# A change to a kernel

A Trainium2 kernel in raw Bass. Each change is traced through the code before it is run; then its result is given, and at the end why.

## The inputs

From the reference program:

~~~python
D_MODEL = 1024
BATCH = 1
SEQ = 512
DEPTH = 1
HEAD_DIM = 128
N_HEADS = D_MODEL // HEAD_DIM
GDN_HEADS = N_HEADS // 2
NSA_HEADS = N_HEADS - GDN_HEADS
GDN_WIDTH = GDN_HEADS * HEAD_DIM
NSA_WIDTH = NSA_HEADS * HEAD_DIM
GDN_CONV = 4
GDN_CHUNK = 64
CMP_BLOCK = 32
CMP_STRIDE = 16
SEL_BLOCK = 64
N_SELECT = 16
WINDOW = 512
Q_BLOCK = 128
D_FF = 2816
FFN_CONV = 3
N_GATES = 3
IN_SPLITS = (GDN_WIDTH, GDN_WIDTH, GDN_WIDTH, GDN_WIDTH, GDN_HEADS, GDN_HEADS,
             NSA_WIDTH, HEAD_DIM, HEAD_DIM, HEAD_DIM, HEAD_DIM, HEAD_DIM, HEAD_DIM,
             N_GATES * NSA_HEADS)
N_IN = 4 * GDN_WIDTH + 2 * GDN_HEADS + NSA_WIDTH + 6 * HEAD_DIM + N_GATES * NSA_HEADS
EPS = 1e-6
NEG_INF = -1e30
FORCE_BONUS = 1e4
CHUNK = 64
N_META = 16
META_PAD = (CHUNK - N_META % CHUNK) % CHUNK
RMS_EPS = 1e-6
GLA_HEADS = 4
GLA_DK = D_MODEL // 8
GLA_DV = D_MODEL // 4
GLA_GATE_RANK = 16
GLA_GATE_NORM = 16.0
GLA_QK = GLA_HEADS * GLA_DK
GLA_VW = GLA_HEADS * GLA_DV
def setup_inputs(seed=0):
    out = dict(first_inputs(seed))
    for name, value in second_inputs(seed + 1).items():
        if name != "x":
            out[name + "_2"] = value
    return out
def setup_inputs(seed=0):
    import zlib
    import numpy as np
    out = dict(_drawn_inputs(seed))
    spreads = {}
    factors = {'norm1_w': 4.274,
     'gdn_out_norm_w': 5.154,
     'nsa_q_norm_w': 8.0,
     'nsa_k_norm_cmp': 29.367,
     'nsa_k_norm_slc': 8.0,
     'nsa_k_norm_win': 8.0,
     'cmp_k_pos': 8.0,
     'cmp_v_pos': 61.259,
     'norm2_w': 3.692,
     'ffn_conv_b': 3.82,
     'gla_b_gate_2': 2.83,
     'gla_norm_w_2': 98.561,
     'ssd_d_2': 200.0,
     'ssd_norm_w_2': 182.304,
     'ln_final_w_2': 22.825,
     'ln_mix_w_2': 3.583,
     'ssd_conv_b_2': 32.753,
     'ln_ffn_w_2': 64.0}
    for name, (base, spread) in spreads.items():
        noise = np.random.default_rng([zlib.crc32(name.encode()), seed]).standard_normal(out[name].shape)
        drawn = base * np.exp(spread * noise) if base else spread * noise
        out[name] = __import__('jax').numpy.asarray(drawn.astype(out[name].dtype))
    for name, factor in factors.items():
        out[name] = (out[name] * factor).astype(out[name].dtype)
    return out
~~~

## The kernel

This version passes the check below. Parts that the changes do not touch are left out, as marked.

~~~python
import concourse.bass as bass
from concourse import mybir
from contextlib import ExitStack
F32 = mybir.dt.float32
R32 = mybir.dt.float32r
U32 = mybir.dt.uint32
B16 = mybir.dt.bfloat16
ALU = mybir.AluOpType
ACT = mybir.ActivationFunctionType
AX = mybir.AxisListType
M, A_, S_ = ALU.mult, ALU.add, ALU.subtract
NEG = -1e30
EPS = 1e-6
class Mark:
    def __init__(self, name, sem, base):
        self.name, self.sem, self.base = name, sem, base
class Line:
    def __init__(self, e):
        self.e, self.met, self.sent, self.end = e, {}, {}, None
    def wait_ge(self, mark, v):
        v += mark.base
        if v > self.met.get(mark.sem.name, 0):
            self.e.wait_ge(mark.sem, v)
            self.met[mark.sem.name] = v
    def then_inc(self, ins, mark):
        ins.then_inc(mark.sem, 1)
        self.sent[mark.name] = self.sent.get(mark.name, 0) + 1
        self.end = (mark, self.sent[mark.name])
    def settle(self):
        self.wait_ge(*self.end)
CHAINS = [
    [("ada_w", 2), ("w1", 24), ("at_s", 48), ("kV_mm", 3), ("ff", 68), ("qk_mm", 12), ("glo_mm", 2), ("vt_mm", 16),
     ("gk_t", 4), ("up_mm", 8), ("dt_mm", 1), ("x_mm", 48), ("gb_mm", 8), ("usk", 12), ("us", 8), ("w2", 8),
     ("wq_mm", 16), ("u_t", 128), ("v_mm", 63), ("vd", 8)],
    [("ada", 22), ("G_mm", 5), ("vm_mm", 4), ("gkd_mm", 4), ("t_mm", 16), ("ijw_mm", 3)],
    [("cmp_h", 4), ("tm_mm", 5), ("g0_mm", 26), ("co_mm", 4), ("gS0_mm", 4), ("dt_c", 2), ("dt_e", 1), ("z_mm", 32),
     ("ab_mm", 96)],
    [("u_mm", 15), ("at_t", 48), ("go_mm", 4), ("gat_mm", 4), ("tM_mm", 4)],
    [("u_all", 15), ("g1_mm", 26), ("wS_mm", 3), ("ga_mm", 16), ("tB_mm", 4)],
    [("me_mm", 1), ("cmp2", 2), ("dc_mm", 2), ("g2_mm", 26), ("go_all", 4), ("gS_mm", 16), ("tBm_mm", 4)],
    [("at_pv", 16), ("go_mm2", 8), ("ss_mm", 32)],
    [("g3_mm", 26), ("gsq_mm", 4), ("cb_mm", 4)],
    [("gall", 4), ("sg_mm", 16)],
    [("scv", 1), ("st_sq", 40)],
    [("hi", 32), ("sco", 16), ("ge_u", 128)],
    [("sc_end", 9), ("wex", 4), ("ph", 64)],
    [("cvs", 12), ("dc_a", 4), ("at_ex", 48), ("c_o", 4), ("fs", 22), ("qk_a", 4), ("vt", 16), ("ga", 16), ("pj_x",
     48), ("gbs", 8), ("mh", 8), ("stg", 96)],
    [("hid", 2), ("me_a", 2), ("g0_sc", 5), ("go_sq", 4), ("fhi", 22), ("gln", 2), ("ge", 8), ("oh", 8), ("dt_x",
     3), ("pj_z", 32)],
    [("me_sq", 1), ("u_sq", 15), ("at_pt", 48), ("go_rt", 4), ("ge_x", 4), ("cv2s", 24)],
    [("u_sr", 5), ("g1_sc", 5), ("go_hi", 4), ("gk_x", 4), ("pj_t", 16)],
    [("w1a", 10), ("g0_ex", 1), ("g2_sc", 5), ("go_c", 8), ("pj_tM", 4)],
    [("at_hi", 16), ("gsq", 8), ("pj_tB", 4)],
    [("g1_ex", 1), ("g3_sc", 5), ("grt", 4), ("pj_tBm", 4)],
    [("g2_ex", 1), ("g3_ex", 1), ("sga", 16)],
    [("ve", 1261), ("fin", 8)],
    [("ada_sum", 22), ("go_rc", 4), ("r1", 8), ("fc", 44), ("qk_v", 8), ("glo", 2), ("G", 5), ("vm", 4), ("om", 8), ("up", 8), ("raw0", 2), ("dt_v", 2), ("ctm", 8), ("gm", 8), ("r2", 8), ("pq", 16), ("seld", 8),
     ("gw", 64), ("fr", 8)],
    [("mods", 1), ("nq", 32), ("wdf", 4), ("pl", 64)],
    [("h", 32), ("wsel", 4)],
    [("ve_end", 9), ("ijw", 3)],
    [("w1v", 2), ("blk", 2), ("u_rc", 5), ("at_mx", 48), ("state", 3), ("go_lo", 4), ("fg", 22), ("gcum", 1),
     ("gkn", 4), ("ol", 8), ("cv2", 24), ("ml", 8), ("ab", 96)],
    [("cv", 12), ("tm", 5), ("at_p", 48), ("c_vn", 3), ("flo", 22), ("ge_d", 4), ("dt_av", 1), ("xe", 32)],
    [("u_fin", 15), ("at_lo", 16), ("go_m", 4), ("rd", 16), ("gk_d", 4), ("ss", 32)],
    [("me_v", 2), ("kc", 2), ("me_h", 1), ("g0_dv", 21), ("ge_n", 4), ("pj_cb", 4)],
    [("dc_v", 3), ("g1_dv", 21), ("gk_c", 4), ("xd", 32)],
    [("g2_dv", 21), ("gkd", 4), ("yi", 16)],
    [("g3_dv", 21), ("gS0", 4), ("yp", 16)],
    [("g2_rd", 1), ("g3_rd", 1), ("gat", 4), ("yv", 16)],
    [("gS", 28), ("mrc", 4)],
    [("grc", 4), ("dgd", 4)],
    [("grs", 4), ("yl", 16)],
]
class Sems:
    def __init__(self, nc, ctx):
        self.made = {}
        for row in CHAINS:
            sem, base = ctx.enter_context(nc.semaphore(row[0][0])), 0
            for name, n in row:
                self.made[name] = Mark(name, sem, base)
                base += n
        self.nc, self.ctx = nc, ctx
    def __call__(self, name):
        if name not in self.made:
            self.made[name] = Mark(name, self.ctx.enter_context(self.nc.semaphore(name)), 0)
        return self.made[name]
def weave(*gens):
    gens = [[g, n, 0.0] for g, n in gens]
    while gens:
        for x in list(gens):
            x[2] += x[1]
            while x[2] >= 1:
                x[2] -= 1
                if next(x[0], 0) == 0:
                    gens.remove(x)
                    break
                yield
def together(*gens):
    for _ in weave(*gens):
        pass
def in_turn(*gens):
    alive = list(gens)
    while alive:
        for x in list(alive):
            if next(x, 0) == 0:
                alive.remove(x)
            yield
def ts(e, out, a, s1, op0, s2=None, op1=None):
    if op1 is None:
        return e.tensor_scalar(out, a, s1, None, op0)
    return e.tensor_scalar(out, a, s1, s2, op0, op1)
def stt(e, out, a, x, b, op0, op1):
    return e.scalar_tensor_tensor(out=out, in0=a, scalar=x, in1=b, op0=op0, op1=op1)
def bc(ap, n):
    a = ap.unsqueeze(2)
    return a.to_broadcast([a.shape[0], a.shape[1], n])
def rep(ap, n):
    a = ap.unsqueeze(1)
    return a.to_broadcast([a.shape[0], n, a.shape[2]])
def flat(ap):
    return ap.rearrange("p a b -> p (a b)")
def quad(ap):
    return ap.rearrange("p (a b) -> p a b", a=4)
CONST = {}
GT = 128
ND = 512 - GT
def const_array():
    import numpy as np
    CONST.clear()
    p = np.arange(128)[:, None]
    i = np.arange(128)[None, :]
    ch = (p // 64) == (i // 64)
    parts = [("ident", p == i), ("ones", np.ones((128, 128))), ("upper", p <= i),
             ("cum64", ch & (p <= i)), ("same64", ch)]
    for l in range(7):
        s = 1 << l
# ... lines 139 to 151 left out
    for name, a in parts:
        CONST[name] = (off, a.shape[1])
        off += a.shape[1]
    return np.concatenate([a.astype(np.float32) for _, a in parts], axis=1)
# ... lines 156 to 213 left out
def _build(nc, D, ctx):
    s = Sems(nc, ctx)
    def sb(name, shape, dt=F32, c=ctx):
        return c.enter_context(nc.sbuf_tensor(name, shape, dt))
    cst = sb("cst", [128, D["consts"].shape[1]])
    C = {k: cst[:, o:o + n] for k, (o, n) in CONST.items()}
    cols = sb("cols", [128, D["cols"].shape[1]])
# ... lines 221 to 250 left out
    def norm_bufs(i, c):
        return ([sb(f"nt{j}_{i}", [128, 512], F32, c) for j in range(2)],
                [sb(f"nq{j}_{i}", [128, 512], F32, c) for j in range(3)],
# ... lines 254 to 259 left out
    with ExitStack() as ar:
# ... lines 261 to 281 left out
        with ExitStack() as a2:
# ... lines 283 to 286 left out
            PC = sb("PC", [32, 128], F32, a2)
# ... lines 288 to 303 left out
    with ExitStack() as ar:
        oT = sb("oT", [128, 8, 512], F32, ar)
        qk = sb("qk", [128, 8, 512], F32, ar)
        with ExitStack() as am:
# ... lines 308 to 312 left out
            msk = sb("msk", [128, 1024], U32, am)
# ... lines 314 to 316 left out
            ggs = [sb(f"ggs{j}", [128, 512], F32, am) for j in range(2)]
            km = sb("km", [128, 4, 16], F32, am)
            Gm = sb("Gm", [128, 4, 16], F32, am)
            kdm = sb("kdm", [128, 16], F32, am)
            kdmt = sb("kdmt", [16, 128], F32, am)
            glg = [sb(f"glg{j}", [128, 8], F32, am) for j in range(2)]
            glr = sb("glr", [128, 4], F32, am)
        with ExitStack() as a2:
            oh = sb("oh", [128, 8, 512], R32, a2)
            ol = sb("ol", [128, 8, 512], R32, a2)
            og = sb("og", [128, 8, 512], F32, a2)
    lt, ltm = flat(oT[:, 0:4, :]), oT[:, 4, 0:64]
    g2w = oT[0:16, 5, :]
    glo = flat(oT[:, 6:8, :])[0:16, 0:528]
    ya = qk
    with ExitStack() as ar:
        def a_set(j, c):
            return {n_: sb(f"{n_}{j}", shp, F32, c) for n_, shp in
                    (("xsg", [128, 4, 512]), ("CTm", [128, 2, 512]), ("Bt", [128, 4, 128]), ("cb", [128, 4, 128]),
                     ("yz", [128, 4, 512]))}
        with ExitStack() as a2:
            sets = [a_set(0, a2)]
            yst = [sb(f"yst{j}", [128, 2, 512], R32, a2) for j in range(2)]
            sets.append(a_set(1, a2))
            dtt = sb("dtt", [128, 5, 32], F32, a2)
            av = sb("av", [128, 5, 32], F32, a2)
            ac = sb("ac", [128, 5, 32], F32, a2)
            nac = sb("nac", [128, 4, 32], F32, a2)
            te = sb("te", [128, 9, 32], F32, a2)
            eal = sb("eal", [128, 8, 32], F32, a2)
            eac = sb("eac", [128, 4, 32], F32, a2)
            Bm = sb("Bm", [16, 128], F32, a2)
            cm = sb("cm", [128, 5, 16], F32, a2)
            ms = sb("ms", [128, 48], F32, a2)
            SS = [sb(f"SS{j}", [128, 512], F32, a2) for j in range(2)]
            xd = sb("xd", [128, 512], F32, a2)
            xe = [sb(f"xe{j}", [128, 512], F32, a2) for j in range(2)]
            sg = sb("sgm", [128, 8, 128], F32, a2)
            zt = sb("zt", [128, 512], F32, a2)
            yt = sb("yt", [128, 512], F32, a2)
            dg = sb("dg", [128, 4, 128], F32, a2)
            raw = [sb(f"raw{j}", [128, 532], F32, a2) for j in range(2)]
            cvo = [sb(f"cvo{j}", [128, 528], F32, a2) for j in range(2)]
            BTg = sb("BTg", [128, 528], F32, a2)
            CTg = sb("CTg", [128, 528], F32, a2)
        gsb = sb("gsb", [128, 8, 512], F32, ar)
        with ExitStack() as a2:
            y23 = [sb(f"y23_{j}", [128, 2, 512], R32, a2) for j in range(2)]
        x2 = sb("x2", [128, 8, 512], F32, ar)
        ysl = [sb(f"ysl{j}", [128, 2, 512], R32, ar) for j in range(3)]
        ya2 = sb("ya2", [128, 8, 512], F32, ar)
        mt = [sb(f"mt{j}", [128, 512], F32, ar) for j in range(3)]
        nb[3] = norm_bufs(3, ar)
        sb("up_to_raw", [128, 1532], F32, ar)
        ysl = [sb(f"ysl{j}", [128, 2, 512], R32, ar) for j in range(3, 6)] + ysl
    dtx, al2, xsm = xd[:, 0:160], flat(sg[:, :, :])[:, 0:256], flat(dg[:, :, :])[0:16, :]
    with ExitStack() as ar:
        sb("choice_lists", [128, 8192], F32, ar)
        pqT = sb("pqT", [128, 16, 512], F32, ar)
        sall = sb("sall", [128, 4, 16, 128], F32, ar)
    IN_SALL = {0: 0, 1: 1, 2: 3, 3: 2}
    gsel = sb("gsel", [128, 2, 128], U32)
    with ExitStack() as ar:
        s_ = sb("s_", [128, 16, 128], F32, ar)
        sr = sb("sr", [128, 256], F32, ar)
        top = sb("top", [128, 16, 16], F32, ar)
        tix = sb("tix", [128, 16, 16], U32, ar)
        sel = sb("sel", [128, 3, 128], F32, ar)
        red8 = sb("red8", [128, 2, 8], F32, ar)
        tops = [top, cols[:, 0:256].rearrange("p (n k) -> p n k", n=16), top, top]
        tixs = [tix, cst[:, 256:512].bitcast(U32).rearrange("p (n k) -> p n k", n=16), tix, tix]
        Ah = [sb(f"Ah{j}", [128, 4, 128], F32, ar) for j in range(2)]
        Bh = [sb(f"Bh{j}", [128, 4, 128], F32, ar) for j in range(2)]
        ub = [sb(f"ub{j}", [128, 1024], F32, ar) for j in range(2)]
        stage = [sb(f"stage{j}", [128, 128, 64], F32, ar) for j in range(2)]
        gst = [sb(f"gst{j}", [128, ND], F32, ar) for j in range(2)]
        dot = sb("dot", [128, 128], F32, ar)
    by_h8 = lambda ap: ap.rearrange("p (h k) -> p h k", h=8)
# ... lines 395 to 401 stand in the diff
    eq = flat(s_[:, 0:8, :]).bitcast(B16).rearrange("p (a n) -> p a n", a=16)
    place = cst[:, CONST["lvl0"][0]:CONST["lvl0"][0] + 1024].bitcast(B16).rearrange("p (a n) -> p a n", a=16)
    with ExitStack() as ar:
        gv = [sb(f"gv{j}", [128, 2, ND], F32, ar) for j in range(3)]
        wv = [sb(f"wv{j}", [128, 6, 2, 64], F32, ar) for j in range(3)]
        sb("past_choice", [128, 656], F32, ar)
        sb("ub_kept", [128, 2048], F32, ar)
        ph = [sb(f"ph{j}", [128, 2, ND], R32, ar) for j in range(2)]
        pl = [sb(f"pl{j}", [128, 2, ND], R32, ar) for j in range(2)]
        with ExitStack() as a2:
            ub += [sb(f"ub{j}", [128, 1024], F32, a2) for j in range(2, 6)]
        ub += [flat(s_[:, 8 * j:8 * j + 8, :]) for j in range(2)]
        x3 = sb("x3", [128, 8, 512], F32, ar)
        acc = sb("acc", [128, 1024], F32, ar)
        gwt = sb("gwt", [128, 128], F32, ar)
        fin = sb("fin", [128, 8, 512], F32, ar)
        sb("past_rows", [128, 2048], F32, ar)
        nb[4] = norm_bufs(4, ar)
    plan = _plan()
    SLOT = {(n, i): k for k, (n, i, _, _) in enumerate(plan)}
    PART = {}
    for k, e in enumerate(plan):
        if e[3]:
            PART[k] = len(PART)
    WHOLE = {q: k for k, q in PART.items()}
    freed, used = {}, {}
    def load(y, k):
        name, i, n, parts = plan[k]
        if k >= 4:
            if k - 4 in PART:
                y.wait_ge(s("parts"), PART[k - 4] + 1)
            else:
                y.wait_ge(*freed[k - 4])
        y.e.dma_start(ring[k % 4][:, 0:n], D[name][i][:, 0:n]).then_inc(s(f"ring{k % 4}").sem, 16)
    def loads(y, name, lo, hi):
        for i in range(lo, hi):
            load(y, SLOT[name, i] + 4)
    def high(a, q):
        k = WHOLE[q]
        n = plan[k][2]
        a.wait_ge(s(f"ring{k % 4}"), 16 * (k // 4 + 1))
        if q >= 2:
            a.wait_ge(*used[q - 2])
        a.then_inc(a.e.activation(wh[q % 2][:, 0:n], ring[k % 4][:, 0:n], ACT.Copy), s("whi"))
    def low(v, q):
        k = WHOLE[q]
        n = plan[k][2]
        v.wait_ge(s("whi"), q + 1)
        v.then_inc(v.e.tensor_tensor(wl[q % 2][:, 0:n], ring[k % 4][:, 0:n], wh[q % 2][:, 0:n].bitcast(F32), S_),
                   s("parts"))
    def next_high(a, name, i):
        if PART[SLOT[name, i]] + 2 < len(PART):
            high(a, PART[SLOT[name, i]] + 2)
    def next_low(v, name, i):
        if PART[SLOT[name, i]] + 2 < len(PART):
            low(v, PART[SLOT[name, i]] + 2)
    def take(p, name, i):
        k = SLOT[name, i]
        if k in PART:
            p.wait_ge(s("parts"), PART[k] + 1)
            return wh[PART[k] % 2], wl[PART[k] % 2]
        p.wait_ge(s(f"ring{k % 4}"), 16 * (k // 4 + 1))
        return ring[k % 4]
    def gone(name, i, sem, v):
        k = SLOT[name, i]
        if k in PART:
            used[PART[k]] = (sem, v)
        else:
            freed[k] = (sem, v)
    def end_sc(a):
        a.then_inc(a.e.activation(dots[:, 0:1], C["ones"][:, 0:1], ACT.Copy), s("sc_end"))
    def end_ve(v):
        v.then_inc(v.e.memset(dots[:, 1:2], 0.0), s("ve_end"))
    def arrive(line, k):
        line.wait_ge(s("sc_end"), k)
        line.wait_ge(s("ve_end"), k)
    def mm(p, out, pairs, start=True, stop=True, check=True):
        for i, (l, r) in enumerate(pairs):
            ins = p.e.matmul(out, l, r, start=start and i == 0, stop=stop and i == len(pairs) - 1,
                             skip_group_check=not check)
        return ins
    def mm3(p, out, pairs, start=True, stop=True, check=True):
        each = []
        for (ah, al), (bh, bl) in pairs:
            each += [(ah, bh), (ah, bl), (al, bh)]
        return mm(p, out, each, start, stop, check)
    def tr(p, out, in_):
        k = in_.shape[0]
# ... lines 490 to 523 left out
    def run(g):
        for _ in g:
# ... lines 526 to 531 left out
    def on_all_rows(p, out, r):
        for j in range(4):
            ins = p.e.matmul(out[:, 128 * j:128 * j + 128], r[:, j:j + 1].to_broadcast([128, 128]), ident, start=j == 0,
# ... lines 535 to 603 left out
    def norm_ve(v, i, src, wcol, shift=None, out=None):
# ... lines 605 to 614 left out
        for k in range(8):
            if out is not None:
                v.then_inc(stt(v.e, out[:, k, :], src[:, k, :], wcol[:, k:k + 1], bank[6][:, :], M, M), s("fin"))
# ... lines 618 to 707 left out
    def units_pe(p, x):
# ... lines 709 to 711 left out
        for j in range(lo, hi):
            T, c = unit[j][0].shape[1], 4 * (j - lo)
# ... lines 714 to 719 left out
    def units_all(p, x):
        lo, hi = UNITS[x]
        p.wait_ge(s("u_sr"), x + 1)
        for j in range(lo, hi):
            T, c = unit[j][0].shape[1], 4 * (j - lo)
# ... lines 725 to 728 left out
            else:
                ins = p.e.matmul(bank[4 + j % 3][:, 0:T], ur[0:T, c:c + 1].to_broadcast([T, 128]), ident[0:T, 0:T],
                                 start=True, stop=True)
            p.then_inc(ins, s("u_all"))
    def units_square(a, x):
        for j in range(*UNITS[x]):
# ... lines 735 to 737 left out
            a.then_inc(a.e.activation(rs[j % 4][:, 0:src.shape[1]], src, ACT.Square), s("u_sq"))
    def units_at(x):
        lo, hi = UNITS[x]
        T = unit[lo][0].shape[1]
        return (slice(0, 128), slice(0, 4 * (hi - lo)), unit[lo][1]) if T == 512 else (slice(0, T), slice(0, 1), unit[lo][1])
    def units_root(a, x):
        r, c, _ = units_at(x)
# ... lines 745 to 754 left out
    def units_scale(v, x):
        for j in range(*UNITS[x]):
            src, _, fac = unit[j]
            v.wait_ge(s("u_all"), j + 1)
            v.then_inc(stt(v.e, src, src, fac, bank[4 + j % 3][:, 0:src.shape[1]], M, M), s("u_fin"))
# ... lines 760 to 784 left out
        v.then_inc(v.e.tensor_tensor(blk[:, 0:16, :], src[:, :, 0:31], bc(pos[:, 0:16], 31), A_), s("ve"))
# ... lines 786 to 861 left out
    def win1_pe(p):
        for n in dense(p, "win1", 0, 24, 2, 8, hk, h_ready(0), lambda n: bank[n % 3][:, :],
# ... lines 864 to 877 left out
            for x, at in enumerate((8, 12, 17, 19, 22)):
                if n == at:
# ... lines 880 to 882 left out
                if n == at + 2:
# ... lines 884 to 1052 left out
    def lane_pe(p, j):
        t = chunk(j)
        for _ in range(j):
            yield
        for i, what in enumerate(LANE):
# ... lines 1058 to 1063 left out
            elif what == "g":
                ins = four(p, ps, lambda h: [(sm["g"][:, j, h:h + 1].to_broadcast([128, 128]), C["upper"])])
            elif what == "beta":
                ins = four(p, ps, lambda h: [(sm["beta"][:, j, h:h + 1].to_broadcast([128, 128]), ident)])
# ... lines 1068 to 1085 left out
    def lane_sc(a, j):
# ... lines 1087 to 1092 left out
        for _ in range(j):
# ... lines 1094 to 1115 left out
    def lane_ve(v, j):
        t, dv = chunk(j), s(f"g{j}_dv")
        ps = quad(bank[j][:, :])
        tt = v.e.tensor_tensor
        AT, XT, Y, X = t["AT"][:, :, :], t["XT"][:, :, :], t["Y"][:, :, :], t["X"]
        for _ in range(j):
# ... lines 1122 to 1153 left out
    CHAIN_AT = {x: n for n, x in enumerate(CHAIN) if x}
    def chain_pe(p):
        lanes_read(p)
        for at in CHAIN:
            yield
            if at is None:
                continue
            what, mt = at
# ... lines 1162 to 1204 left out
    def chain_sc(a):
        for n in range(len(CHAIN)):
# ... lines 1207 to 1209 left out
            for mt in range(4):
                t, at = chunk(mt), CHAIN_AT["norm", mt]
# ... lines 1212 to 1216 left out
                if n == at + 1:
# ... lines 1218 to 1222 left out
    def chain_ve(v):
        tt = v.e.tensor_tensor
        for n, step in enumerate(CHAIN):
# ... lines 1226 to 1228 left out
            for mt in range(4):
                t, at = chunk(mt), CHAIN_AT["norm", mt]
# ... lines 1231 to 1245 left out
                if n == at:
# ... lines 1247 to 1277 left out
    def attn_pe(p):
        for n in range(51):
# ... lines 1280 to 1304 left out
            if n >= 5 and n % 3 == 2:
# ... lines 1306 to 1313 left out
                pairs = [(vcmp[0:31, :], PC[0:31, 0:128])]
                pairs += [(tm[:, j, 128 * b:128 * b + 128], PT[b][:, 128 * j:128 * j + 128])
                          for b in range(2) for j in range(mt + 1)]
                p.then_inc(mm(p, pm[:, 128:256], pairs, check=False), s("at_pv"))
# ... lines 1318 to 1358 left out
                v.then_inc(v.e.tensor_reduce(s4[:, 0:1], ps[:, 0:span_of(n)], AX.X, ALU.max), s("ve"))
# ... lines 1360 to 1595 left out
    def gla_in_ve(v):
# ... lines 1597 to 1603 left out
                v.then_inc(v.e.tensor_copy(km[:, n - 4, :], ps[:, 0:16]), s("ve"))
# ... lines 1605 to 1609 left out
        for x in range(2):
            v.wait_ge(s("glo_mm"), x + 1)
            v.wait_ge(s("xsp"), 16)
# ... lines 1613 to 1634 left out
    def logs_sc(a):
        a.wait_ge(s("xsp"), 16)
# ... lines 1637 to 1677 left out
    def gprep_ve(v, h):
        tt = v.e.tensor_tensor
# ... lines 1680 to 1691 left out
        v.then_inc(v.e.tensor_copy(glg[h % 2][:, :].unsqueeze(2), by8(eG)[:, :, 63:64]), s("ve"))
        v.settle()
        v.then_inc(tt(by8(eN), Gh3[:, :, 63:64].to_broadcast([128, 8, 64]), Gh3, S_), s("ge_d"))
# ... lines 1695 to 2138 left out
        tt = v.e.tensor_tensor
# ... lines 2140 to 2168 left out
        tt = v.e.tensor_tensor
# ... lines 2170 to 2191 left out
            v.then_inc(v.e.tensor_copy(flat(ac[:, :, :]), bank[3][:, 0:160]), s("ve"))
# ... lines 2193 to 2202 left out
            v.then_inc(v.e.tensor_copy(te[:, 8, :], x[:, 4, :]), s("ve"))
    def scan_pe(p, t, o):
# ... lines 2205 to 2223 left out
        elif o == 0:
# ... lines 2225 to 2230 left out
            for q in range(2):
                for h in range(4):
                    hx = 8 * g + 4 * q + h
                    ins = mm(p, bank[3 + q][:, 128 * h:128 * h + 128],
                             [(av[:, j, hx:hx + 1].to_broadcast([128, 128]), C["cum64"])], start=h == 0, check=False)
# ... lines 2236 to 2305 left out
        tt = v.e.tensor_tensor
# ... lines 2307 to 2460 left out
        end_sc(a)
    def out2_ve(v):
        tt = v.e.tensor_tensor
        for i in range(6):
            next_low(v, "upssd", i)
        def lower(n):
            v.wait_ge(s("mh"), n + 1)
            v.then_inc(tt(hl[:, n, 16:528], mt[n % 3][:, :], hh[:, n, 16:528].bitcast(F32), S_), s("ml"))
        arrive(v, 7)
        v.wait_ge(s("ya2"), 16)
        for n in range(8):
            m = mt[n % 3][:, :]
            v.wait_ge(s("us"), n + 1)
            v.then_inc(tt(m, gsb[:, n, :], ob[n][:, :], M), s("ve"))
            v.settle()
            v.then_inc(tt(m, m, ya2[:, n, :], A_), s("gm"))
            if n:
                lower(n - 1)
            if n == 5:
                next_low(v, "upssd", 6)
        lower(7)
        next_low(v, "upssd", 7)
        v.wait_ge(s("x2"), 16)
        for n in range(8):
            v.wait_ge(s("w2"), n + 1)
            v.then_inc(tt(x2[:, n, :], x2[:, n, :], ob[n][:, :], A_), s("r2"))
            norm_add(v, 3, n - 1)
            if n in (1, 3, 5):
                next_low(v, "wout2", n // 2)
        norm_mean(v, 3)
        next_low(v, "wout2", 3)
        norm_ve(v, 3, x2, cc["lnffn"])
        end_ve(v)
    def score_part(p, n):
        if n == 0:
            p.wait_ge(s("subk"), 16)
        p.wait_ge(s("pq"), n + 1)
        if n >= 4:
            p.wait_ge(s("sco"), n - 3)
        for j in range(4):
            x = IN_SALL[j]
            ins = mm(p, bank[4 + n % 4][:, 128 * x:128 * x + 128], [(pqT[:, n, 128 * j:128 * j + 128], s_[:, n, :])],
                     start=j == 0, check=False)
        p.then_inc(ins, s("sco_mm"))
    def score_pe(p):
        for n in dense(p, "wq", 0, 16, 2, 8, hk, h_ready(3), lambda n: bank[n % 4][:, :],
                       lambda n: (s("pq"), n - 3) if n >= 4 else None, s("wq_mm"), 0):
            if n >= 2:
                score_part(p, n - 2)
        score_part(p, 14)
        score_part(p, 15)
    def score_sc(a):
        arrive(a, 8)
        for n in range(16):
            if n >= 2 and n % 2 == 0:
                next_high(a, "wq", n // 2 - 1)
            if n >= 2:
                scores_sc(a, n - 2)
        next_high(a, "wq", 7)
        scores_sc(a, 14)
        scores_sc(a, 15)
        a.wait_ge(s("xsp"), 32)
        end_sc(a)
    def scores_sc(a, n):
        a.wait_ge(s("sco_mm"), n + 1)
        a.then_inc(a.e.activation(sall[:, :, n, :], quad(bank[4 + n % 4][:, :]), ACT.Copy), s("sco"))
    def top16(v, vals, idx, src, scratch):
        v.settle()
        v.then_inc(v.e.max(vals[:, 0:8], src), s("ve"))
        v.settle()
        v.then_inc(v.e.max_index(idx[:, 0:8], vals[:, 0:8], src), s("ve"))
        v.then_inc(v.e.match_replace(scratch, vals[:, 0:8], src, -3e38), s("ve"))
        v.settle()
        v.then_inc(v.e.max(vals[:, 8:16], scratch), s("ve"))
        v.settle()
        v.then_inc(v.e.max_index(idx[:, 8:16], vals[:, 8:16], scratch), s("ve"))
    def early_ve(v, n):
# ... lines 2538 to 2543 stand in the diff
        for n in range(16):
            v.wait_ge(s("wq_mm"), n + 1)
            v.then_inc(v.e.tensor_copy(pqT[:, n, :], bank[n % 4][:, :]), s("pq"))
# ... lines 2547 to 2570 stand in the diff
            v.wait_ge(s("sload"), 16 * (j - EARLY + 1))
            for n in range(16):
                top16(v, top[:, n, :], tix[:, n, :], s_[:, n, :], sr[:, 0:128])
                if n % 2:
                    yield
# ... lines 2576 to 2596 stand in the diff
            v.then_inc(ts(v.e, digit[x], pix[:, :, :], by, op), s("ve"))
        v.settle()
        by_kh = lambda ap: ap.rearrange("p (k h) -> p h k", h=8)
        v.then_inc(stt(v.e, by_kh(paf[0]), digit[1], -12.0, digit[0], A_, ALU.max), s("ve"))
        v.then_inc(stt(v.e, digit[2].bitcast(F32), pix[:, :, :], 64.0, digit[2], ALU.is_lt, M), s("ve"))
        v.settle()
        v.then_inc(tt(by_kh(paf[1]), digit[2].bitcast(F32), digit[3], A_), s("ve"))
        yield
        for c in range(2):
            v.settle()
            v.then_inc(tt(eq, rep(paf[c], 16), place, ALU.is_equal), s("ve"))
            yield
            v.settle()
            e4 = eq.rearrange("p a (k h) -> p a k h", h=8)
            v.then_inc(tt(e4, e4, keys[:, c].unsqueeze(2).to_broadcast([128, 16, 16, 8]), M), s("ve"))
            yield
            for n in (8, 4, 2):
                v.settle()
                v.then_inc(tt(eq[:, 0:n, :], eq[:, 0:n, :], eq[:, n:2 * n, :], A_), s("ve"))
            if j >= 2 and c == 0:
                v.wait_ge(s("ijw_mm"), j - 1)
            v.settle()
            v.then_inc(tt(by_h8(sel[:, c, :]), by_kh(eq[:, 0, :]), by_kh(eq[:, 1, :]), A_), s("seld"))
            yield
        w3 = sel[:, 2, :].rearrange("p (h k) -> p h k", h=8)
        v.then_inc(tt(w3, best[:, :, :], best[:, :, 0:1].to_broadcast([128, 8, 16]), S_), s("wdf"))
        v.wait_ge(s("wex"), j + 1)
        v.then_inc(v.e.tensor_reduce(red8[:, 0, :], w3, AX.X, A_), s("ve"))
        v.settle()
        v.then_inc(v.e.reciprocal(red8[:, 1, :], red8[:, 0, :]), s("ve"))
        v.settle()
        v.then_inc(tt(w3, w3, bc(red8[:, 1, :], 16), M), s("wsel"))
        if j == 0:
            v.then_inc(stt(v.e, gsel[:, 0, :], sel[:, 0, :], 128.0, sel[:, 1, :], M, A_), s("gsel"))
            v.wait_ge(s("wsel"), 1)
            v.then_inc(v.e.tensor_copy(gsel[:, 1, :].bitcast(F32), sel[:, 2, :]), s("gsel"))
        yield
    def top_sy(y, j):
        if j >= EARLY:
            y.wait_ge(s("seld"), 2 * j)
            y.wait_ge(s(f"ssp{j % 2}"), 16)
            y.e.dma_start(s_[:, :, :], sd_[j].rearrange("p (a b) -> p a b", a=16)).then_inc(s("sload").sem, 16)
        yield from top_idle(j)
    def quads(j):
        return [(32 * j + q - 32, q) for q in range(32)]
    WST = 192, 176
    def hot_pe(p, j):
        yield
        yield
        p.wait_ge(s("wsel"), j + 1)
        if j == 1:
            p.wait_ge(s("hT"), 2)
        else:
            p.wait_ge(s("ijw"), j - 1)
        for c in range(3):
            ins = tr(p, bank[4][:, 128 * c:128 * c + 128], sel[:, c, :])
        p.then_inc(ins, s("ijw_mm"))
        yield
        yield
        yield
        for t, q in quads(j):
            if t >= 3:
                p.wait_ge(s("stg"), t - 2)
            p.wait_ge(s("ab"), t + 1)
            for z in range(4):
                ins = mm(p, bank[5 + t % 3][:, 128 * z:128 * z + 128], [(Ah[t % 2][:, z, :], Bh[t % 2][:, z, :])],
                         start=z == 0, check=False)
            p.then_inc(ins, s("ab_mm"))
            yield
        yield
    def hot_sc(a, j):
        for _ in range(5):
            yield
        if j == 1:
            a.wait_ge(s("ssp0"), 16)
            a.wait_ge(s("ssp1"), 16)
        for t, q in quads(j):
            b, place = t // 16, stage[t // 16 % 2]
# ... lines 2675 to 2681 left out
    def hot_ve(v, j):
        for _ in range(3):
# ... lines 2684 to 2689 left out
        for t, q in quads(j):
            if t >= 2:
                v.wait_ge(s("ab_mm"), t - 1)
            v.e.tensor_tensor(Bh[t % 2][:, :, :], rep(C["iota"], 4), bc(ijw[:, 1, 4 * q:4 * q + 4], 128), ALU.is_equal)
# ... lines 2694 to 2699 left out
        for _ in range(3):
# ... lines 2701 to 2713 left out
        for q in range(32):
            yield
            if q in (16, 18, 20, 22):
                spill(y, 2 * j - 2, (q - 16) // 2)
        yield
    ROWS = 0, 16, 32, 64, 68
    def choose(turn, top, hot, rows, start):
        yield from turn
        yield from top(0)
        yield from top(1)
        yield from weave((hot(1), 1), (top(2), 0.75), (rows(ROWS[0], ROWS[1]), 0.4))
        yield from weave((hot(2), 1), (top(3), 0.75), (rows(ROWS[1], ROWS[2]), 0.4))
        yield from weave((hot(3), 1), (rows(ROWS[2], ROWS[3]), 0.8))
        yield from rows(ROWS[3], ROWS[4])
        yield from start
    def turn_idle():
        for _ in range(8):
            yield
    def rows_idle(n0, n1):
        for _ in range(n0, n1):
            yield
    def rows_sy(y, n0, n1):
        for n in range(n0, n1):
            if n0 == ROWS[3] and n - n0 == 0:
                spill(y, 5, 0)
            if n0 == ROWS[3] and n - n0 == 3:
                for i in range(3):
                    fetch(y, i)
            yield
    def rows_ve(v, n0, n1):
        for n in range(n0, n1):
            gather_ve(v, n)
            yield
    def choose_pe(p):
        yield from choose(turn_pe(p), top_idle, lambda j: hot_pe(p, j), rows_idle, start_pe(p))
    def choose_sc(a):
        yield from choose(turn_sc(a), lambda j: top_sc(a, j), lambda j: hot_sc(a, j), rows_idle, start_sc(a))
    def choose_ve(v):
        yield from choose(turn_idle(), lambda j: top_ve(v, j), lambda j: hot_ve(v, j), lambda m, n: rows_ve(v, m, n),
                          start_ve(v))
    def choose_sy(y):
        yield from choose(turn_idle(), lambda j: top_sy(y, j), lambda j: hot_sy(y, j), lambda m, n: rows_sy(y, m, n),
                          start_sy(y))
    def u_pe(p):
        for t in range(128):
            if t % 2 == 0:
                w = tiles(take(p, "u", t // 2), 2, 8)
            if t >= 4:
                p.wait_ge(s("ge_u"), t - 3)
            mm3(p, bank[t % 4][:, 0:ND], [(w(t % 2, k), hkd(k)) for k in range(4)], stop=False)
            yield
            p.then_inc(mm3(p, bank[t % 4][:, 0:ND], [(w(t % 2, k), hkd(k)) for k in range(4, 8)], start=False), s("u_t"))
            if t % 2:
                gone("u", t // 2, s("u_t"), t + 1)
            yield
    def u_sc(a):
        for t in range(128):
            yield
            if t % 2:
                next_high(a, "u", t // 2)
            a.wait_ge(s("u_t"), t + 1)
            if t >= 2:
                a.wait_ge(s(f"gst{t % 2}"), 16 * (t // 2))
            a.then_inc(a.e.activation(gst[t % 2][:, :], bank[t % 4][:, 0:ND], ACT.Gelu_apprx_tanh), s("ge_u"))
            yield
    def u_ve(v):
        for t in range(128):
            if t > 2 and t % 2 == 0:
                next_low(v, "u", t // 2 - 1)
            yield
            yield
        next_low(v, "u", 63)
    def u_sy(y):
        for t in range(128):
            if t % 2 == 0:
                loads(y, "u", t // 2, t // 2 + 1)
            yield
# ... lines 2791 to 2797 stand in the diff
        a.wait_ge(s("ssp0"), 16)
        together((u_sc(a), 1), (choose_sc(a), CHOOSE))
    def experts_ve(v):
        arrive(v, 9)
        next_low(v, "u", 0)
        together((u_ve(v), 1), (choose_ve(v), CHOOSE))
    vbank = [bank[(4 + d) % 8] for d in range(8)]
    def fetch(y, i):
        if i < 3:
            y.wait_ge(s("ab_mm"), 96)
            y.wait_ge(s("gd"), RT)
            y.wait_ge(s("wst0"), WST[0])
            y.wait_ge(s("wst1"), 128)
            y.wait_ge(s("wfirst"), 16)
            for b in range(2):
                y.wait_ge(s(f"gst{b}"), 16 * (i + 1))
        else:
            y.wait_ge(s("pl"), i - 2)
            y.wait_ge(s("wst1"), WST[1])
            for b in range(2):
                y.wait_ge(s(f"gst{b}"), 16 * (i + 1))
        y.e.dma_start(gv[i % 3][:, :, :], gd_[i]).then_inc(s(f"gv{i % 3}").sem, 16)
        y.e.dma_start(wv[i % 3][:, :, :, :].rearrange("p b x t -> p b (x t)"),
                      wd_[:, i].rearrange("b i x t -> i b (x t)")).then_inc(s(f"gv{i % 3}").sem, 16)
    def weigh(v, i):
        v.wait_ge(s(f"gv{i % 3}"), 32 * (i // 3 + 1))
        g4 = gv[i % 3][:, :, :].rearrange("p x (b t) -> p x b t", b=6)
        for x in range(2):
            ins = v.e.tensor_tensor(g4[:, x], g4[:, x], wv[i % 3][:, :, x, :], M)
        v.then_inc(ins, s("gw"))
    def upper(a, i):
        a.wait_ge(s("gw"), i + 1)
        if i >= 2:
            a.wait_ge(s("v_mm"), i - 1)
        a.then_inc(a.e.activation(ph[i % 2][:, :, :], gv[i % 3][:, :, :], ACT.Copy), s("ph"))
    def lower(v, i):
        v.wait_ge(s("ph"), i + 1)
        v.then_inc(v.e.tensor_tensor(pl[i % 2][:, :, :], gv[i % 3][:, :, :], ph[i % 2][:, :, :].bitcast(F32), S_), s("pl"))
    def turn_pe(p):
        p.wait_ge(s("sco"), 14)
        for x in range(2):
            for k in range(4 * x, 4 * x + 4):
                for n_, h_ in enumerate((hh, hl)):
                    ins = p.e.matmul(bank[4 + x][:, 128 * (k % 4):128 * (k % 4) + 128], h_[:, k, 16:16 + GT].bitcast(F32),
                                     ident, start=k % 4 == 0 and n_ == 0, stop=True, skip_group_check=True)
            p.then_inc(ins, s("hT_mm"))
        yield from turn_idle()
    def turn_sc(a):
        yield
        yield
        for x in range(2):
            a.wait_ge(s("hT_mm"), x + 1)
            a.then_inc(a.e.activation(hT[:, 4 * x:4 * x + 4, :], quad(bank[4 + x][:, :]), ACT.Copy), s("hT"))
        for _ in range(6):
            yield
    RT, RU = ROWS[-2:]
    def ub_of(n):
        if n < ROWS[2]:
            return n % 2
        return (0, 1, 6, 7)[(n - ROWS[2]) % 4] if n < RT else (2, 3, 4, 5, 0, 1)[(n - RT) % 6]
    def gather_po(g):
        g.wait_ge(s("gsel"), 2)
        for n in range(256):
            if n == RT:
                g.wait_ge(s("wst0"), WST[0])
            if n == ROWS[2] + 2:
                g.wait_ge(s("seld"), 8)
            if 2 <= n < ROWS[2] + 2:
                g.wait_ge(s("gd"), n - 1)
            elif ROWS[2] + 4 <= n < RT:
                g.wait_ge(s("gd"), n - 3)
            elif n >= RT + 4:
                g.wait_ge(s("gd"), n - 5)
            b = ub_of(n)
            g.e.indirect_dma_start(ub[b][:, :], None, D["urow" if n < 128 else "vrow"],
                                   bass.IndirectOffsetOnAxis(gsel[:, 0, n % 128:n % 128 + 1], 0)
                                   ).then_inc(s(f"ub{b}").sem, 16)
    GATHER_AT = [range(RU + (256 - RU) * i // 61, RU + (256 - RU) * (i + 1) // 61) if i < 61 else () for i in range(64)]
    def gather_ve(v, n):
        b, m = ub_of(n), n % 128
        u = ub[b][:, :]
        if n == 0:
            v.wait_ge(s("hT"), 2)
        v.wait_ge(s(f"ub{b}"), 16 * (sum(ub_of(k) == b for k in range(n)) + 1))
# ... lines 2882 to 2903 left out
    def start_idle():
        for _ in range(7):
            yield
    def start_sy(y):
# ... lines 2908 to 2910 left out
        for _ in range(4):
# ... lines 2912 to 2914 left out
    def start_sc(a):
        for _ in range(6):
# ... lines 2917 to 2920 left out
    def start_ve(v):
        for _ in range(5):
# ... lines 2923 to 2961 left out
    def v_ve(v):
# ... lines 2963 to 2977 left out
        norm_ve(v, 4, x3, cc["lnfin"], out=fin)
    def v_sy(y):
# ... lines 2980 to 2986 left out
        for d in range(8):
            y.wait_ge(s("fin"), d + 1)
            y.e.dma_start(D["out"][:, d, :], fin[:, d, :]).then_inc(s("out").sem, 16)
# ... lines 2990 to 3026 left out
    def sync(e):
# ... lines 3028 to 3052 left out
        y.e.dma_start(xd_, x1[:, :, :]).then_inc(s("xsp").sem, 16)
        arrive(y, 4)
        y.e.dma_start(msk[:, :], D["masks"]).then_inc(s("msk").sem, 16)
        y.wait_ge(s("xsp"), 16)
# ... lines 3057 to 3114 left out
        y.e.dma_start(xd_, x2[:, :, :]).then_inc(s("xsp").sem, 16)
# ... lines 3116 to 3119 left out
        together((u_sy(y), 1), (choose_sy(y), CHOOSE))
# ... lines 3121 to 3131 left out
def _layout(I):
    import numpy as np
    f = {k: np.asarray(v) for k, v in I.items()}
    g = {k: (v[0] if v.shape[0] == 1 else v) for k, v in f.items()}
    def fm(W, per):
        K, N = W.shape
        a = W.reshape(K // 128, 128, N // 128 // per, per, 128)
        return np.ascontiguousarray(a.transpose(2, 1, 3, 0, 4)).reshape(N // 128 // per, 128, -1)
    def tmj(W, n):
        K, N = W.shape
# ... lines 3142 to 3208 left out
    for name, a in parts:
        COLS[name] = (off, a.shape[1])
        off += a.shape[1]
    o["cols"] = np.ascontiguousarray(np.concatenate([a for _, a in parts], axis=1))
# ... lines 3213 to 3216 left out
def kernel(**inputs):
# ... lines 3218 to 3224 left out
    for name, a in arrays.items():
        D[name] = nc.dram_tensor("in_" + name, a.shape, _mybir.dt.from_np(a.dtype), kind="ExternalInput").ap()
# ... lines 3227 to 3231 left out
~~~

## The check

Each version is built for the chip and then run in the instruction-level simulator with its race detector on. The run must end, and the outputs must be finite and agree with the reference within bounds. A version can fail by a data race, a semaphore race, a deadlock, NaN or inf, wrong values, a read of memory that it has not written, or a refusal by the build. The simulator fills memory that was never written with NaN and refuses most reads of bytes that still belong to an earlier tile.

## Change 1, to the kernel above

~~~diff
--- before.py
+++ after.py
@@ -395,7 +395,9 @@
     spare = hlu[:, :, 16:16 + GT]
     ijw = spare[:, 0:3, :]
     paf = [spare[:, 3 + c, 0:64].bitcast(B16) for c in range(2)]
-    best, pix = by_h8(spare[:, 5, :]), by_h8(spare[:, 6, :].bitcast(U32))
+    bests = [by_h8(Bh[0][:, 2 * j, :]) for j in range(2)] + [by_h8(spare[:, 5, :])] * 2
+    pixs = [by_h8(Bh[0][:, 2 * j + 1, :].bitcast(U32)) for j in range(2)] + [by_h8(spare[:, 6, :].bitcast(U32))] * 2
+    early = [ub[j][:, 0:896].rearrange("p (h c) -> p h c", h=8) for j in range(2)]
     hT = hhu[:, :, 16:16 + GT]
     cand = flat(s_[:, 0:7, :]).rearrange("p (h c) -> p h c", h=8)
     digit = [by_h8(s_[:, 8 + x, :].bitcast(U32)) for x in range(4)]
@@ -2538,6 +2540,22 @@
         v.wait_ge(s("sco"), n + 1)
         for j in range(2):
             top16(v, tops[j][:, n, :], tixs[j][:, n, :], sall[:, IN_SALL[j], n, :], sr[:, 0:128])
+    def early_pairs_ve(v, j, h):
+        v.settle()
+        pairs = tops[j][:, 2 * h:2 * h + 2, :]
+        for a0, a1, nb_, at in ((0, 4, 16, 0), (4, 16, 4, 64)):
+            shape = [128, a1 - a0, nb_]
+            v.then_inc(v.e.tensor_tensor(early[j][:, h, at:at + (a1 - a0) * nb_].rearrange("p (a b) -> p a b", b=nb_),
+                                         pairs[:, 0, a0:a1].unsqueeze(2).to_broadcast(shape),
+                                         pairs[:, 1, 0:nb_].unsqueeze(1).to_broadcast(shape), A_), s("ve"))
+        top16(v, bests[j][:, h, :], pixs[j][:, h, :], early[j][:, h, :], sr[:, 0:112])
+    def early_turn_ve(v, n):
+        early_ve(v, n)
+        if n == 1:
+            v.wait_ge(s("xsp"), 32)
+        if n % 2:
+            for j in range(2):
+                early_pairs_ve(v, j, n // 2)
     def score_ve(v):
         arrive(v, 8)
         v.then_inc(v.e.tensor_copy(place, bc(C["iota"][:, 0:16], 128)), s("ve"))
@@ -2547,24 +2565,24 @@
             if n % 2:
                 next_low(v, "wq", n // 2)
             if n >= 3:
-                early_ve(v, n - 3)
+                early_turn_ve(v, n - 3)
         for n in range(13, 16):
-            early_ve(v, n)
+            early_turn_ve(v, n)
         end_ve(v)
     EARLY = 2
     def top_idle(j):
-        for _ in range((11 if j >= EARLY else 0) + 1 + 8 + 1 + 6 + 1):
+        for _ in range((11 + 8 if j >= EARLY else 0) + 1 + 1 + 6 + 1):
             yield
     def top_sc(a, j):
         w3 = sel[:, 2, :].rearrange("p (h k) -> p h k", h=8)
-        for _ in range((11 if j >= EARLY else 0) + 1 + 8 + 1 + 6):
+        for _ in range((11 + 8 if j >= EARLY else 0) + 1 + 1 + 6):
             yield
         a.wait_ge(s("wdf"), j + 1)
         a.then_inc(a.e.activation(w3, w3, ACT.Exp), s("wex"))
         yield
     def top_ve(v, j):
         tt = v.e.tensor_tensor
-        top, tix = tops[j], tixs[j]
+        top, tix, best, pix = tops[j], tixs[j], bests[j], pixs[j]
         if j >= EARLY:
             for _ in range(3):
                 yield
@@ -2576,21 +2594,23 @@
         v.settle()
         if j == 0:
             v.wait_ge(s("hT_mm"), 2)
-        pairs = top[:, :, :].rearrange("p (h c) k -> p h c k", c=2)
-        for a0, a1, nb_, at in ((0, 4, 16, 0), (4, 16, 4, 64)):
-            shape = [128, 8, a1 - a0, nb_]
-            v.then_inc(tt(cand[:, :, at:at + (a1 - a0) * nb_].rearrange("p h (a b) -> p h a b", b=nb_),
-                          pairs[:, :, 0, a0:a1].unsqueeze(3).to_broadcast(shape),
-                          pairs[:, :, 1, 0:nb_].unsqueeze(2).to_broadcast(shape), A_), s("ve"))
-        v.settle()
+        if j >= EARLY:
+            pairs = top[:, :, :].rearrange("p (h c) k -> p h c k", c=2)
+            for a0, a1, nb_, at in ((0, 4, 16, 0), (4, 16, 4, 64)):
+                shape = [128, 8, a1 - a0, nb_]
+                v.then_inc(tt(cand[:, :, at:at + (a1 - a0) * nb_].rearrange("p h (a b) -> p h a b", b=nb_),
+                              pairs[:, :, 0, a0:a1].unsqueeze(3).to_broadcast(shape),
+                              pairs[:, :, 1, 0:nb_].unsqueeze(2).to_broadcast(shape), A_), s("ve"))
+            v.settle()
         keys = flat(top[:, 0:8, :]).bitcast(B16)[:, 0:256].rearrange("p (c a h) -> p c a h", c=2, a=16)
         for c in range(2):
             v.then_inc(v.e.tensor_copy(keys[:, c].rearrange("p a h -> p h a"),
                                        tix[:, :, :].rearrange("p (h c) k -> p h c k", c=2)[:, :, c, :]), s("ve"))
         yield
-        for h in range(8):
-            top16(v, best[:, h, :], pix[:, h, :], cand[:, h, :], sr[:, 0:112])
-            yield
+        if j >= EARLY:
+            for h in range(8):
+                top16(v, best[:, h, :], pix[:, h, :], cand[:, h, :], sr[:, 0:112])
+                yield
         v.settle()
         for x, (op, by) in enumerate(((ALU.logical_shift_right, 4), (ALU.logical_shift_right, 2), (ALU.bitwise_and, 12),
                                       (ALU.bitwise_and, 3))):
@@ -2791,7 +2811,7 @@
             y.wait_ge(s("ge_u"), t + 1)
             y.e.dma_start(gd_[t // 2][:, t % 2, :], gst[t % 2][:, :]).then_inc(s(f"gst{t % 2}").sem, 16)
             yield
-    CHOOSE = 1.14
+    CHOOSE = 1.07
     def experts_pe(p):
         together((u_pe(p), 1), (choose_pe(p), CHOOSE))
     def experts_sc(a):
~~~

### Trace

1. The diff by hunk.
   - Hunk 1: `best`/`pix` become the lists `bests`/`pixs`. For j=0,1 they lie in `Bh[0]` rows 0 to 3, otherwise in `spare` as before. `early[j]` is `ub[j][:, 0:896]`.
   - Hunk 2: adds `early_pairs_ve` and `early_turn_ve`, with new `s("ve")` increments and a wait for `xsp` 32.
   - Hunk 3: `score_ve` calls `early_turn_ve`; the yield counts of `top_idle` and `top_sc` change; `top_ve` picks the per-j lists.
   - Hunk 4: the `cand` sums and the eight `top16` calls run only for j>=2.
   - Hunk 5: `CHOOSE` goes from 1.14 to 1.07.

2. Does `Bh[0]`/`ub` overlap live data in the score phase? In order from the base, with gsel first (256 words): `s_` to 2304, `sr` to 2560, `top` to 2816, `tix` to 3072, `sel` to 3456, `red8` to 3472, `Ah` to 4496, `Bh` to 5520, `ub` to 7568. In the earlier layout `gsb` fills 0 to 4096 and `x2` fills 4096 to 8192. `choice_lists` keeps `pqT` and `sall` from 8192 up, so those are clear. `x2` does overlap `Bh[0]` and `ub`. Its remaining reader is the spill `y.e.dma_start(xd_, x2[:, :, :])`, and `v.wait_ge(s("xsp"), 32)` at n=1 precedes the first early write. The full count means that the read has ended, so this closes.

3. Can that wait hang? It stands in VectorE's loop at n=4, before later `next_low` calls for "wq". A hang would need sync to wait, before it issues the spill, on those parts or on anything else that depends on VectorE's work behind this wait. The lines before the spill are left out, so this stays open without evidence of a cycle.

4. Shapes. With `(0,4,16,0)`, 4 x 16 = 64 sums go to columns 0 to 63. With `(4,16,4,64)`, 12 x 4 = 48 go to 64 to 111. Each head has 896/8 = 112 columns, which matches `sr[:, 0:112]`. `tops[j][:, 2*h:2*h+2, :]` gives the same two lists as the old `(h c)` view. All operands are fp32 in SBUF on VectorE; `max_index` writes a U32 bitcast of the same size. This is legal.

5. Same-engine order. The Trainium skill's Vector engine page says that program order does not make a read after write safe there. `early_pairs_ve` begins with `v.settle()`, so the `tops` values have landed. Its two sums write disjoint columns, and `top16` begins with `v.settle()` before it reads them. `top_ve` settles before `keys` overwrites `top`, and again before `pix` is read. These close.

6. Later writers of the new homes. The gathers into `ub[0]`, `ub[1]` wait for `gsel` 2, which top_ve(0) raises after all score work. `Bh[0]` is rewritten in `hot_ve(1)`, which `choose` starts after `top(1)` has finished reading `bests[1]` and `pixs[1]`. No overlap follows.

7. Yields. For j<2, `top_ve` yields 1 after keys, 1 after the digits, 6 in the c loop and 1 at the end: 9. `top_idle` gives 1+1+6+1 = 9, and `top_sc` gives 8 then 1. For j>=2 all have 19 more: `3+8` plus the eight heads, by `11 + 8`. The lanes stay aligned, and `CHOOSE` changes on all of them together.

8. Does the number of `ve` increments still agree with the tables? `CHAINS` has `[("ve", 1261), ("fin", 8)]`. `Sems` gives one semaphore to the row and sets the base of `fin` to 1261. `wait_ge` adds `v += mark.base`, while `then_inc` always adds 1 to the shared semaphore. So `y.wait_ge(s("fin"), d + 1)` waits for 1262 to 1269.

9. In the passing version the last wait needs 1269 in all, so there are at least 1261 `ve` increments there. Any excess would let the output DMA start before its `fin` row is written, so the correct count is exactly 1261.

10. The change in count. Removed: the `cand` sums, 2 per j for j=0,1, which is 4. The 16 moved `top16` calls keep 5 increments each, so they add nothing. Added: `early_pairs_ve` increments `ve` twice per (j, h), and n odd from 1 to 15 gives 8 heads for each of 2 lists: 2 x 8 x 2 = 32. The net is +28, so `ve` reaches 1289. No hunk alters the 1261.

11. The consequence at the end. VectorE issues 1289 `ve` increments, then the eight `fin` ones, ending at 1297. Sync's wait for 1262 is met by the 1262nd increment, with 27 more `ve` increments still to come before the first `fin` write. All eight waits, to 1269, are met by `ve` increments alone. So `y.e.dma_start(D["out"][:, d, :], fin[:, d, :])` no longer has an order against `stt(v.e, out[:, k, :], ...)` in `norm_ve`.

12. Which kind does it count as? All increments of that semaphore come from VectorE in one order, so the waits are determinate: not a semaphore race. It is also not a hang, since every value is reached. The DMA read of `fin` and VectorE's write of it are unordered: a data race on SBUF. If the read comes first it takes bytes that `fin` has not received, so an unwritten or stale read is the near alternative. Where the last 27 `ve` increments lie sets the timing, not the missing order.

13. Weighing: buffer reuse, settles, shapes and yields hold. The `xsp` wait has an unseen neighbour but no shown fault. The stale base of `fin` is certain on every schedule, and it loosens all eight output transfers. The forecast is a failure by a data race between the output DMA and the writes of `fin`, with a stale read second.

Verdict before the run: it fails with a data race (chance of passing: 4 in 100).

### Result

The version read memory that it had not written, or went out of bounds.

~~~text
RuntimeError: Attempt to read data for sbuf tensor fin (id: 255) accessed memory that's potentially conflicting with
  - stage1 (line 217, 
~~~

## Trying a fix

Steps 8 to 11 found this: with 1289 `ve` increments against a base of 1261, the output DMA may read `fin` early. The message names that tensor and `stage1`, whose bytes `fin` reuses; it is cut after line 217. The base must become 1289.

~~~diff
--- before.py
+++ after.py
@@ -55,5 +55,5 @@
     [("g1_ex", 1), ("g3_sc", 5), ("grt", 4), ("pj_tBm", 4)],
     [("g2_ex", 1), ("g3_ex", 1), ("sga", 16)],
-    [("ve", 1261), ("fin", 8)],
+    [("ve", 1289), ("fin", 8)],
     [("ada_sum", 22), ("go_rc", 4), ("r1", 8), ("fc", 44), ("qk_v", 8), ("glo", 2), ("G", 5), ("vm", 4), ("om", 8), ("up", 8), ("raw0", 2), ("dt_v", 2), ("ctm", 8), ("gm", 8), ("r2", 8), ("pq", 16), ("seld", 8),
      ("gw", 64), ("fr", 8)],
~~~

With the base at 1289, the eight waits run from 1290 to 1297, so each output transfer needs its own `fin` increment. The count is the risk: 32 new sums less 4 old ones gives 28, and one too many would hang the last wait. The refused read stands at the end of the sync program, so the `xsp` wait did not hang; a late race report remains possible. A pass is likely. Chance of passing: 93 in 100.

The patched version passed the check.

The run confirms that the base was the fault: with 1289 the build, the values and the race detector all pass, though nothing was run on a chip. The patch cures the order without adding any beyond the matching `fin` increments, and gives up neither an overlap nor a part of the change. No hunk was tested alone. The printed lines show no other base to mend.

## Why change 1 failed

A mark's wait adds its base, while each increment adds 1 to the semaphore of its row. The base of `fin` must therefore equal the number of `ve` increments before it, as it did before the change.

A chip could be harmed as well: nothing in the printed code holds the DMA back, so it could send stale bytes to `out` (not run on a chip).

The trace in hindsight. Steps 8 to 11 reached the cause. Step 12 chose the wrong form: "The DMA read of `fin` and VectorE's write of it are unordered: a data race on SBUF", with the stale read only as "near alternative". It did not give its own step 11 its full weight: the first wait is met with 27 `ve` increments outstanding, so the early read can meet a tensor with no write yet, over space earlier held by others. The check states that such a read is refused, and step 13 should have put it first.

Step 9's count cannot be recounted from the printed lines; the patched version, which passes with 28 more, bears it out.

Step 3 left the `xsp` wait open; the patched version keeps that wait and runs, so it did not hang.

To carry over. When a change adds or removes increments on a mark that shares a semaphore with later marks, recount it against its entry in the table; if the base is too low, the later waits pass early, and a first-ever write behind them can make the failure a stale read; if it is too high, a later wait can hang.
